# Stack of mixer and gated feed-forward layers on 256 tokens, width 1024

A Trainium2 kernel in raw Bass, and a series of changes to it. Each change is traced through the code, then its result is given.

The kernel records one instruction list per engine in a `Line` object, and `put` attaches semaphore waits for the tokens it is given, then returns a token that counts that engine's signals. Weights arrive as units through four `raw` slots, and `stream_split` turns each into a copy in `whi` (ScalarE) and a residual in `wlo` (VectorE), five slots each. `transposed_to` does the same for activations, into `XTh` and `XTl`, and `turn` does it for the feed-forward hidden values, into `HTh` and `HTl`. `product` and `product_gu` multiply those buffers on TensorE into eight PSUM banks, with `F32R` equal to float32 and only the high parts used. `freed`, `bank_free`, `state["xt_free"]`, `ht_free` and `state["junk"]` carry the tokens that let a buffer be written again.

## The inputs

The reference program's inputs, by name, type and shape:

~~~text
x: float32 [1, 256, 1024]
p: float32 [2, 1, 256, 256]
ffn1_norm: float32 [2, 1024]
ffn1_wi: float32 [2, 1024, 5632]
ffn1_wo: float32 [2, 2816, 1024]
mix_norm: float32 [2, 1024]
w_in: float32 [2, 1024, 4360]
b_igate: float32 [2, 4]
b_fgate: float32 [2, 4]
ml_out_norm: float32 [2, 4, 128]
q_norm: float32 [2, 64]
k_norm: float32 [2, 64]
sinks: float32 [2, 8]
rel_bias: float32 [32, 8]
w_a: float32 [2, 512, 1024]
w_b: float32 [2, 512, 1024]
w_out: float32 [2, 1024, 1024]
ffn2_norm: float32 [2, 1024]
ffn2_wi: float32 [2, 1024, 5632]
ffn2_wo: float32 [2, 2816, 1024]
ple_norm: float32 [2, 1024]
w_ple_gate: float32 [2, 1024, 1024]
w_ple: float32 [2, 256, 1024]
ffn1_norm_2: float32 [2, 1024]
ffn1_w_gate_2: float32 [2, 1024, 2816]
ffn1_w_up_2: float32 [2, 1024, 2816]
ffn1_w_down_2: float32 [2, 2816, 1024]
mix_norm_2: float32 [2, 1024]
w_in_2: float32 [2, 1024, 2304]
conv_dw_2: float32 [2, 31, 256]
conv_dw_bias_2: float32 [2, 256]
conv_ln_gain_2: float32 [2, 256]
conv_ln_bias_2: float32 [2, 256]
pool_w_2: float32 [2, 4, 64, 64]
pool_scale_2: float32 [2, 256]
q_norm_2: float32 [2, 64]
k_norm_2: float32 [2, 64]
lambda_q1_2: float32 [2, 64]
lambda_k1_2: float32 [2, 64]
lambda_q2_2: float32 [2, 64]
lambda_k2_2: float32 [2, 64]
attn_subln_2: float32 [2, 128]
w_out_2: float32 [2, 1024, 1024]
ffn2_norm_2: float32 [2, 1024]
ffn2_w_gate_2: float32 [2, 1024, 2816]
ffn2_w_up_2: float32 [2, 1024, 2816]
ffn2_w_down_2: float32 [2, 2816, 1024]
post_norm_2: float32 [2, 1024]
~~~

## The kernel

This version passes the check below. Parts that the changes do not touch are left out, as marked.

~~~python
import math
from contextlib import ExitStack
import numpy as np
import concourse.bass as bass
from concourse import mybir
F32 = mybir.dt.float32
F32R = mybir.dt.float32
BF16 = mybir.dt.bfloat16
ALU = mybir.AluOpType
ACT = mybir.ActivationFunctionType
AXX = mybir.AxisListType.X
P = 128
D = 1024
S = 256
KD = D // P
FF = 2816
NG = FF // 256
EPS = 1e-6
UC = 1024
NEG = -1.0e30
RAW_SLOTS = 4
W_SLOTS = 5
HT_SLOTS = 4
MIX1 = [("g0", 264), ("sq", 512), ("qk", 512), ("mv", 512), ("mo", 512),
        ("ga0", 512), ("ga1", 512), ("gb0", 512), ("gb1", 512)]
MIX2 = [("conv", 512), ("q", 512), ("k", 512), ("v", 512), ("pool", 256)]
BC1 = [("oln", 512), ("qn", 64), ("kn", 64), ("sink", 8), ("gb", 8)]
BC2 = [("qn", 64), ("kn", 64), ("lng", 256), ("lnb", 256), ("psc", 256), ("subln", 128), ("post", 1024), ("lam", 256)]
def spans(items):
    out, at = {}, 0
    for name, n in items:
        out[name] = (at, at + n)
        at += n
    return out, at
def ffn_order():
    order = [("gu", 0)]
    for g in range(1, NG):
        order += [("gu", g), ("o", g - 1)]
    return order + [("o", NG - 1)]
class Line:
    def __init__(self, sem, serial=False):
        self.sem, self.n, self.prog, self.passed, self.serial = sem, 0, [], {}, serial
    def put(self, call, after=(), inc=True, signal=None):
        need = {}
        if self.serial and self.n:
            after = [after, (self.sem, self.n)]
        for sem, value in flat(after):
            if self.passed.get(sem.name, 0) < value:
                self.passed[sem.name] = value
                need[sem.name] = (sem, value)
        if signal is None and inc:
            self.n += 1
            signal = (self.sem, 1)
        self.prog.append((list(need.values()), call, signal))
        return (self.sem, self.n)
    def run(self, eng):
        for waits, call, signal in self.prog:
            for sem, value in waits:
                eng.wait_ge(sem, value)
            ins = call(eng)
            if signal is not None:
                ins.then_inc(signal[0], signal[1])
def flat(after):
    for x in after:
        if not x:
            continue
        if isinstance(x, tuple):
            yield x
        else:
            yield from flat(x)
def program(nc, d, out):
    ctx = ExitStack()
    with ctx:
        def sb(name, shape, dt=F32):
            return ctx.enter_context(nc.sbuf_tensor(name, shape, dt))
        def sem(name):
            return ctx.enter_context(nc.semaphore(name))
        PE, VE, SE, SP = (Line(sem("s_" + n)) for n in ("pe", "dve", "act", "sp"))
        PO = Line(sem("s_pool"), serial=True)
# ... lines 80 to 83 left out
        HTl = sb("HTl", [P, 2 * HT_SLOTS, S], F32R)
        XTh = sb("XTh", [P, KD, S], F32R)
        XTl = sb("XTl", [P, KD, S], F32R)
        X = sb("X", [P, 2, D])
        junk = sb("junk", [P, D], BF16)
        sbuf_s = sb("sbuf_s", [P, 2, 2, 256])
        sbuf_h = sb("sbuf_h", [P, 2, 2, 256])
        ident = sb("ident", [P, P])
        st = sb("st", [P, 2, 400])
        cst = sb("cst", [P, 4])
        gcol = sb("gcol", [P, 14 * KD])
        pb = [ctx.enter_context(nc.psum_tensor(f"pb{i}", [P, 512], F32)) for i in range(8)]
        bank_free = [[] for _ in range(8)]
        def mm(o, l, r, start, stop, after=(), inc=False):
            return PE.put(lambda e: e.matmul(o, l, r, start=start, stop=stop), after, inc)
        def tr(o, i, after=(), inc=False):
            n = i.shape[0]
            return PE.put(lambda e: e.transpose(o, i, ident[0:n, 0:n]), after, inc)
        def act(o, i, f, after=(), scale=1.0, bias=None, acc=None):
            kw = {"scale": scale}
            if bias is not None:
                kw["bias"] = bias
            if acc is not None:
                kw["accum_out"] = acc
            return SE.put(lambda e: e.activation(o, i, f, **kw), after)
        def tt(o, a, b, op, after=()):
            return VE.put(lambda e: e.tensor_tensor(o, a, b, op), after)
        def stt(o, a, s, b, op0, op1, after=()):
            return VE.put(lambda e: e.scalar_tensor_tensor(out=o, in0=a, scalar=s, in1=b, op0=op0, op1=op1), after)
        def ts(o, a, s1, s2, op0, op1=None, after=()):
            if op1 is None:
                return VE.put(lambda e: e.tensor_scalar(o, a, s1, None, op0), after)
            return VE.put(lambda e: e.tensor_scalar(o, a, s1, s2, op0, op1), after)
        def cp(o, i, after=()):
            return VE.put(lambda e: e.tensor_copy(o, i), after)
        def red(o, i, op, after=()):
            return VE.put(lambda e: e.tensor_reduce(o, i, AXX, op), after)
        def recip(o, i, after=()):
            return VE.put(lambda e: e.reciprocal(o, i), after)
        def p_ts(o, a, s1, s2, op0, op1, after=()):
            return PO.put(lambda e: e.tensor_scalar(o, a, s1, s2, op0, op1), after)
        def p_pow(o, a, b, after=()):
            return PO.put(lambda e: e.tensor_tensor(o, a, b, ALU.pow), after)
        def load(line, dst, src, after=()):
            s = sem(f"s_ld{len(loads)}")
            loads.append(s)
            line.put(lambda e: e.dma_start(dst, src), after, signal=(s, 16))
            return (s, 16)
# ... lines 132 to 137 left out
        def stream_dma(to):
            while at["dma"] < min(to, n_units) and at["dma"] - RAW_SLOTS < at["split"]:
                u = at["dma"]
                c = units[u]
                dst, src = raw[u % RAW_SLOTS][:, 0:c], d["W"][u, :, 0:c]
                after = split_tok[u - RAW_SLOTS] if u >= RAW_SLOTS else ()
                SP.put(lambda e, dst=dst, src=src: e.dma_start(dst, src), after,
                       signal=(raw_sem[u % RAW_SLOTS], 16))
                dma_tok[u] = (raw_sem[u % RAW_SLOTS], 16 * (u // RAW_SLOTS + 1))
                at["dma"] += 1
        def stream_split(to):
            while at["split"] < min(to, n_units):
                u = at["split"]
                if u >= W_SLOTS and u - W_SLOTS not in freed:
                    return
                stream_dma(u + 1)
                c = units[u]
                r, h, l = raw[u % RAW_SLOTS][:, 0:c], whi[u % W_SLOTS][:, 0:c], wlo[u % W_SLOTS][:, 0:c]
                slot = freed.get(u - W_SLOTS)
                th = act(h, r, ACT.Copy, [dma_tok[u], slot])
                tl = tt(l, r, h.bitcast(F32), ALU.subtract, [dma_tok[u], slot, th])
                split_tok[u] = [th, tl]
                at["split"] += 1
                stream_dma(u + 1 + RAW_SLOTS)
        def next_unit():
            u = at["use"]
            at["use"] += 1
            stream_split(u + W_SLOTS - 1)
            assert at["split"] > u
            return u, whi[u % W_SLOTS], wlo[u % W_SLOTS], split_tok[u]
        def product(lh, ll, chunks, ready, ncols, kper, banks, begin=True, end=True):
            done = {}
            nk = len(chunks)
            for k0 in range(0, nk, kper):
                u, h, l, got = next_unit()
                jobs = [(t, b) for b in range(len(banks[0])) for t in range(2)]
                for j, (t, b) in enumerate(jobs):
                    bank, c0, n = banks[t][b]
                    for k in range(k0, k0 + kper):
                        c = chunks[k]
                        wc = (k - k0) * ncols + c0
                        o = pb[bank][:, 0:n]
                        ah, al = lh[:, c, t * P:(t + 1) * P], ll[:, c, t * P:(t + 1) * P]
                        bh, bl = h[:, wc:wc + n], l[:, wc:wc + n]
                        first, last = begin and k == 0, end and k == nk - 1
                        tok = mm(o, ah, bh, first, last, [got, ready(c, t), bank_free[bank] if first else ()], inc=True)
                        fin = j == len(jobs) - 1 and k == k0 + kper - 1
                        if last:
                            done[(t, b)] = tok
                        if fin:
                            freed[u] = tok
            return done
        small = {"set": 0, "at": 0}
        def col(n):
            a = st[:, small["set"], small["at"]:small["at"] + n]
            small["at"] += n
            assert small["at"] <= 400
            return a
        def new_layer():
            small["set"] ^= 1
            small["at"] = 0
        def rstd(ss, n, count, after, extra=None):
            v, r = col(n), col(n)
            a = p_ts(v, ss, 1.0 / count, EPS, ALU.mult, ALU.add, after)
            a = p_pow(r, v, cst[:, 0:1].to_broadcast([P, n]), [a, t_cst])
            if extra is not None:
                r2 = col(n)
                a = p_ts(r2, r, extra, 0.0, ALU.mult, ALU.add, [a])
                r = r2
            return r, a
        t_id = load(SP, ident[:, :], d["ident"])
        t_x = load(SP, X[:, :, :], d["x"])
        t_gcol = load(SP, gcol[:, :], d["gcol"])
        t_cst = PO.put(lambda e: e.memset(cst[:, :], -0.5))
        x_tok = {(t, n): [t_x] for t in range(2) for n in range(2)}
        state = {"xt_free": [], "junk": []}
        def transposed_to(src_of, src_tok, scale_of, banks):
            toks = {}
            for c in range(KD):
                bank = banks[c % len(banks)]
                for t in range(2):
                    k = tr(pb[bank][:, t * P:(t + 1) * P], src_of(t, c),
                           [src_tok(t, c), bank_free[bank], t_id], inc=(t == 1))
                o = pb[bank][:, 0:S]
                g = scale_of(c)
                if g is None:
                    th = act(XTh[:, c, :], o, ACT.Copy, [k, state["xt_free"]])
                    tl = tt(XTl[:, c, :], o, XTh[:, c, :].bitcast(F32), ALU.subtract, [k, th])
                else:
                    th = act(XTh[:, c, :], o, ACT.Copy, [k, state["xt_free"], t_gcol], scale=g)
                    tl = stt(XTl[:, c, :], o, g, XTh[:, c, :].bitcast(F32), ALU.mult, ALU.subtract, [k, th, t_gcol])
                bank_free[bank] = [tl]
                toks[c] = [th, tl]
            return toks
        def norm(which):
            toks = transposed_to(lambda t, c: X[:, t, c * P:(c + 1) * P],
                                 lambda t, c: x_tok[(t, c // 4)],
                                 lambda c: gcol[:, which * KD + c:which * KD + c + 1], [4, 5, 6, 7])
            ss = col(2)
            for t in range(2):
                a = act(junk[:, :], X[:, t, :], ACT.Square, [x_tok[(t, 0)], x_tok[(t, 1)], state["junk"]],
                        acc=ss[:, t:t + 1])
                state["junk"] = [a]
            r, a = rstd(ss, 2, D, [a])
            state["x_read"] = [a, toks[KD - 1]]
            return (lambda c, t: toks[c]), r, a
        def add_to_x(done, factor, banks):
            for n in range(2):
                for t in range(2):
                    b = banks[t][n]
                    xs = X[:, t, n * 512:(n + 1) * 512]
                    tok = stt(xs, pb[b][:, :], factor, xs, ALU.mult, ALU.add, [done[(t, n)], state["x_read"]])
                    bank_free[b] = [tok]
                    x_tok[(t, n)] = [tok]
        OB = [[0, 1], [2, 3]]
        WIDE = [[(OB[t][n], n * 512, 512) for n in range(2)] for t in range(2)]
        ht_free = [[] for _ in range(HT_SLOTS)]
        ht_tok = {}
        sh = {"s": [[], []], "h": [[], []]}
        def ffn(which):
            ready, r, r_tok = norm(which)
            h_tok = {}
            o_done = {}
            def gate_up(g):
                q = g % 2
                b0 = 4 + 2 * q
                banks = [[(b0 + t, 0, 512)] for t in range(2)]
                done = product_gu(g, banks)
                toks = []
                for t in range(2):
                    b = pb[b0 + t]
                    a = act(sbuf_s[:, q, t, :], b[:, 0:256], ACT.Silu, [done[t], r_tok, sh["s"][q]],
                            scale=r[:, t:t + 1])
                    v = stt(sbuf_h[:, q, t, :], b[:, 256:512], r[:, t:t + 1], sbuf_s[:, q, t, :],
                            ALU.mult, ALU.mult, [a, sh["h"][q]])
                    bank_free[b0 + t] = [v]
                    toks.append(v)
                sh["s"][q] = toks
                h_tok[g] = toks
            def product_gu(g, banks):
                done = {}
                for i in range(4):
                    if i == 2 and g >= 1:
                        turn(g - 1)
                    u, h, l, got = next_unit()
                    for t in range(2):
                        bank = banks[t][0][0]
                        o = pb[bank][:, :]
                        for k in (2 * i, 2 * i + 1):
                            ah, al = XTh[:, k, t * P:(t + 1) * P], XTl[:, k, t * P:(t + 1) * P]
                            w0 = (k % 2) * 512
                            tok = mm(o, ah, h[:, w0:w0 + 512], k == 0, k==KD-1,
                               [got, ready(k, t), bank_free[bank] if k == 0 else ()],inc=True)
                            last = k == KD - 1
                            fin = t == 1 and k % 2 == 1
                            if last:
                                done[t] = tok
                            if fin:
                                freed[u] = tok
                                state["xt_free"] = [tok]
                return done
            def turn(g):
                q, slot = g % 2, g % HT_SLOTS
                bank = 4 + 2 * q
                for k in range(2):
                    for t in range(2):
                        p = tr(pb[bank][:, k * S + t * P:k * S + (t + 1) * P], sbuf_h[:, q, t, k * P:(k + 1) * P],
                               [h_tok[g], bank_free[bank]], inc=(k == 1 and t == 1))
                sh["h"][q] = [p]
                hh = HTh[:, 2 * slot:2 * slot + 2, :].rearrange("p k t -> p (k t)")
                hl = HTl[:, 2 * slot:2 * slot + 2, :].rearrange("p k t -> p (k t)")
                th = act(hh, pb[bank][:, :], ACT.Copy, [p, ht_free[slot]])
                tl = tt(hl, pb[bank][:, :], hh.bitcast(F32), ALU.subtract, [p, th, ht_free[slot]])
                bank_free[bank] = [tl]
                ht_tok[slot] = [th, tl]
            def down(g):
                slot = g % HT_SLOTS
                done = product(HTh, HTl, [2 * slot, 2 * slot + 1], lambda c, t: ht_tok[slot], 1024, 1, WIDE,
                               begin=(g == 0), end=(g == NG - 1))
                ht_free[slot] = [freed[at["use"] - 1]]
                o_done.update(done)
            for kind, g in ffn_order():
                if kind == "gu":
                    gate_up(g)
                else:
                    if g == NG - 1:
                        turn(g)
                    down(g)
            add_to_x(o_done, 0.5, OB)
        t_ident_small = t_id
        c1, n1 = spans([("tri", 512), ("eye", 512), ("cmask", 256), ("sel", 512), ("bc", 656), ("bias", 2048),
                        ("pin", 512), ("sq", 1024), ("sqT", 1024), ("kT", 512), ("qk", 1024), ("qkT", 1024),
                        ("vx", 1032), ("E", 1536), ("pr", 3072), ("prT", 3072), ("mo", 1024), ("gab", 4096),
                        ("rows", 512)])
        bc1, _ = spans(BC1)
        bc2, _ = spans(BC2)
        first = ExitStack()
        scr = first.enter_context(nc.sbuf_tensor("scr1", [P, n1], F32))
        PTh = first.enter_context(nc.sbuf_tensor("PTh", [P, 2, S], F32R))
        PTl = first.enter_context(nc.sbuf_tensor("PTl", [P, 2, S], F32R))
        def part(name, **kw):
            a = scr[:, c1[name][0]:c1[name][1]]
            return a.rearrange(kw["form"], **{k: v for k, v in kw.items() if k != "form"}) if kw else a
        tri = part("tri", form="p (s t) -> p s t", s=2)
        eye = part("eye", form="p (s t) -> p s t", s=2)
# ... lines 343 to 345 left out
        def bcp1(name):
            return part("bc")[:, bc1[name][0]:bc1[name][1]]
# ... lines 348 to 357 left out
        for h in range(8):
            k = mm(pb[h][:, 0:384], rbT[0:33, h, :], oh[0:33, :], True, True, [t_rb1, t_rb, t_oh], inc=True)
            v = cp(stage[:, h, :], pb[h][:, 0:384], [k])
            bank_free[h] = [v]
# ... lines 362 to 367 left out
        def headed(a, n):
            return a.rearrange("p (h e) -> p h e", h=n)
        def mixer1(layer):
            ready, r, r_tok = norm(4 * layer + 1)
            fr = state["free1"]
            t_bc = load(PO, part("bc"), d["bc1"][layer:layer + 1, :].to_broadcast([P, 656]), fr)
# ... lines 374 to 383 left out
            E = part("E", form="p (h n) -> p h n", h=4)
# ... lines 385 to 393 left out
            T = {}
            turn_bank = {"n": 0}
            pair = {"n": 0}
            def chain_bank():
                turn_bank["n"] += 1
                return 4 + (turn_bank["n"] - 1) % 4
            def group(ncols):
                b0 = 2 * (pair["n"] % 2)
                pair["n"] += 1
                banks = [[(b0 + t, 0, ncols)] for t in range(2)]
                done = product(XTh, XTl, list(range(KD)), ready, ncols, 2, banks)
                state["xt_free"] = [done[(1, 0)]]
                return b0, done
            def g_small():
                b0, done = group(264)
                T["gz"], T["skv"] = [], []
                for t in range(2):
                    b = pb[b0 + t]
                    v = stt(gz[:, t, :], b[:, 0:8], r[:, t:t + 1], bcp1("gb"), ALU.mult, ALU.add,
                            [done[(t, 0)], r_tok, t_bc])
                    a = act(sbuf_h[:, 0, t, :], b[:, 8:264], ACT.Copy, [v, sh["h"]], scale=r[:, t:t + 1])
                    bank_free[b0 + t] = [a]
                    T["gz"].append(v)
                    T["skv"].append(a)
            def g_copy(dst, key, form=None, on_act=True):
                b0, done = group(512)
                T[key] = []
                for t in range(2):
# ... lines 422 to 424 left out
                    if on_act:
                        a = act(dst(t), src, ACT.Copy, [done[(t, 0)], r_tok, fr], scale=r[:, t:t + 1])
                    else:
                        a = ts(dst(t), src, r[:, t:t + 1], None, ALU.mult, after=[done[(t, 0)], r_tok, fr])
                    bank_free[b0 + t] = [a]
                    T[key].append(a)
            def gates_a():
                f = gz[:, :, 4:8]
                e1, mx, nlf = (col(8).rearrange("p (t n) -> p t n", t=2) for _ in range(3))
                a = act(e1, f, ACT.Abs, [T["gz"]])
                a = act(e1, e1, ACT.Exp, [a], scale=-1.0)
                m = ts(mx, f, -1.0, 0.0, ALU.mult, ALU.max, [T["gz"]])
                v = ts(e1, e1, 1.0, None, ALU.add, after=[a])
                a = act(e1, e1, ACT.Ln, [v])
                T["nlf"] = [tt(nlf, e1, mx, ALU.add, [a, m])]
                T["nlf_ap"] = nlf
            def gates_b():
# ... lines 442 to 445 left out
                for s in range(2):
                    mm(o, gz[:, s, 0:4], eye[:, s, :], s == 0, False, w)
                for s in range(2):
                    k = mm(o, nlf[:, s, :], tri[:, s, :], False, s == 1, inc=(s == 1))
                v = cp(arow, o, [k, fr])
                bank_free[b] = [v]
                T["arow"] = v
                T["mrow"] = VE.put(lambda e: e.tensor_tensor_scan(mrow, arow, arow, 0.0, ALU.max, ALU.max), [v])
            def gates_c():
                nlf = T["nlf_ap"]
                b = chain_bank()
                for t in range(2):
                    for s in range(2):
                        mm(pb[b][:, 4 * t:4 * t + 4], tri[:, s, t * P:(t + 1) * P], nlf[:, s, :], s == 0, s == 1,
                           [T["arow"], T["mrow"], bank_free[b], T["nlf"]])
                for i, row in enumerate((arow, mrow)):
# ... lines 462 to 473 left out
            def qk_norm():
                a = act(tmp, sq, ACT.Square, [T["sq"], sh["s"]])
                ssq, ssk = col(16), col(4)
                v1 = red(ssq, tmp.rearrange("p t (h e) -> p (t h) e", e=64), ALU.add, [a])
                rq, p1 = rstd(ssq, 16, 64, [v1], 0.125)
                a = act(tmp[:, :, 0:128], sk, ACT.Square, [T["skv"], v1])
                v2 = red(ssk.rearrange("p (t g) -> p t g", t=2),
                         tmp[:, :, 0:128].rearrange("p t (g e) -> p t g e", e=64), ALU.add, [a])
# ... lines 482 to 518 left out
            def logits(t):
                nk, j0 = (P, P) if t == 0 else (2 * P, 0)
                pr = pr0 if t == 0 else pr1
                per = 512 // nk
                T[("lg", t)] = []
                for par in range(2):
                    for i0 in range(0, 4, per):
                        b = chain_bank()
                        rows = slice(64 * par, 64 * par + 64)
                        for i in range(i0, i0 + per):
                            g = (2 * i + par) // 4
                            k = mm(pb[b][:, (i - i0) * nk:(i - i0 + 1) * nk], sqT[rows, i, t * P:(t + 1) * P],
                                   kT[rows, g, 0:nk], True, True, [T["kT"], T["sqT"], bank_free[b]],
                                   inc=(i == i0 + per - 1))
                        h0 = 4 * par + i0
# ... lines 534 to 537 left out
            def soft(t):
                pr = pr0 if t == 0 else pr1
                m, nm, den, es, rec = (col(8) for _ in range(5))
                v = red(m, pr, ALU.max, [T[("lg", t)]])
# ... lines 542 to 545 left out
                for h in range(8):
                    a = act(pr[:, h, :], pr[:, h, :], ACT.Exp, [n], bias=nm[:, h:h + 1], acc=den[:, h:h + 1])
                v = tt(den, den, es, ALU.add, [a, es_t])
                T[("rec", t)] = recip(rec, den, [v])
# ... lines 550 to 607 left out
            def decay():
                A = T["a_ap"]
# ... lines 610 to 621 left out
            def scores():
                T["Wt"] = []
                for h in range(4):
                    b = chain_bank()
                    rows = slice(64 * (h % 2), 64 * (h % 2) + 64)
                    q, kk = qkT[rows, h // 2, :], qkT[rows, 2 + h // 2, :]
                    mm(pb[b][:, 0:256], kk[:, 0:P], q, True, True, [T["qkT"], bank_free[b]])
                    k = mm(pb[b][:, 256:384], kk[:, P:2 * P], q[:, P:2 * P], True, True, inc=True)
                    v = tt(E[:, h, :], E[:, h, :], pb[b][:, 0:384], ALU.mult, [k, T["E"]])
                    bank_free[b] = [v]
                    T["Wt"].append(v)
# ... lines 633 to 657 left out
            def recall_norm():
                ss = col(8)
                a = act(tmp, qk, ACT.Square, [T["hA"], T["kd"]])
                v = red(ss, tmp.rearrange("p t (h e) -> p (t h) e", e=128), ALU.add, [a])
                rr, p = rstd(ss, 8, 128, [v])
                T["hA2"] = []
                for t in range(2):
                    h3 = headed(qk[:, t, :], 4)
                    v = tt(h3, h3, rr[:, 4 * t:4 * t + 4].unsqueeze(2).to_broadcast([P, 4, 128]), ALU.mult, [p])
                    v = tt(qk[:, t, :], qk[:, t, :], bcp1("oln"), ALU.mult, [v, t_bc])
                    v = tt(qk[:, t, :], qk[:, t, :], mo[:, t, :], ALU.mult, [v, T["sig_mo"]])
                    T["hA2"].append(v)
            def sigmoids():
                T["sig_mo"] = act(mo, mo, ACT.Sigmoid, [T["mo"]])
                T["sig"] = [act(gab[:, w, :, :], gab[:, w, :, :], ACT.Sigmoid, [T[f"g{w}0"], T[f"g{w}1"]])
                            for w in range(2)]
            def part_turn(src, tok, c_at, key):
                for c0 in (0, 2):
                    b = chain_bank()
# ... lines 677 to 778 left out
        def part2(name, **kw):
            a = scr2[:, c2[name][0]:c2[name][1]]
            return a.rearrange(kw["form"], **{k: v for k, v in kw.items() if k != "form"}) if kw else a
        def bcp2(name):
            return part2("bc")[:, bc2[name][0]:bc2[name][1]]
# ... lines 784 to 792 left out
        def mixer2(layer):
            ready, r, r_tok = norm(8 + 3 * layer + 1)
            fr = state["free2"]
            lam0 = 0.8 - 0.6 * math.exp(-0.3 * layer)
# ... lines 797 to 801 left out
            z = part2("z", form="p (t n) -> p t n", t=2)
            acc = part2("acc", form="p (c t) -> p c t", c=2)
            y = part2("y", form="p (t n) -> p t n", t=2)
            q, k_, v_ = (part2(n, form="p (t n) -> p t n", t=2) for n in ("q", "k", "v"))
# ... lines 806 to 812 left out
            T = {}
            turn_bank = {"n": 0}
            pair = {"n": 0}
            def chain_bank():
                turn_bank["n"] += 1
                return 4 + (turn_bank["n"] - 1) % 4
            def group(ncols, kper=2):
                b0 = 2 * (pair["n"] % 2)
                pair["n"] += 1
                banks = [[(b0 + t, 0, ncols)] for t in range(2)]
                done = product(XTh, XTl, list(range(KD)), ready, ncols, kper, banks)
                state["xt_free"] = [done[(1, 0)]]
                return b0, done
            def g_copy(dst_, key, ncols=512, kper=2):
                b0, done = group(ncols, kper)
                T[key] = []
                for t in range(2):
                    a = act(dst_[:, t, :], pb[b0 + t][:, 0:ncols], ACT.Copy, [done[(t, 0)], r_tok, fr],
                            scale=r[:, t:t + 1])
                    bank_free[b0 + t] = [a]
                    T[key].append(a)
            def lam():
                lr = bcp2("lam").rearrange("p (a b e) -> p a b e", a=2, b=2)
                pl = col(128).rearrange("p (a e) -> p a e", a=2)
                v = tt(pl, lr[:, :, 0, :], lr[:, :, 1, :], ALU.mult, [t_bc])
                s2 = col(2)
                v = red(s2, pl, ALU.add, [v])
                a = act(s2, s2, ACT.Exp, [v])
                nl = col(1)
                v = tt(nl, s2[:, 1:2], s2[:, 0:1], ALU.subtract, [a])
                T["nlam"] = ts(nl, nl, -lam0, None, ALU.add, after=[v])
                T["nlam_ap"] = nl
            def conv_in():
                b0, done = group(512)
                T["z"] = []
                for t in range(2):
                    b = pb[b0 + t]
                    a = act(tmp[:, t, 0:256], b[:, 256:512], ACT.Sigmoid, [done[(t, 0)], r_tok, sh["s"]],
                            scale=r[:, t:t + 1])
                    v = stt(z[:, t, :], b[:, 0:256], r[:, t:t + 1], tmp[:, t, 0:256], ALU.mult, ALU.mult, [a, fr])
                    bank_free[b0 + t] = [v]
                    T["z"].append(v)
            def conv_turn():
                b = chain_bank()
                for c in range(2):
                    for t in range(2):
                        k = tr(pb[b][:, c * S + t * P:c * S + (t + 1) * P], z[:, t, c * P:(c + 1) * P],
                               [T["z"], bank_free[b]], inc=(c == 1 and t == 1))
                a = act(zp[:, :, 15:271], pb[b][:, :].rearrange("p (c t) -> p c t", c=2), ACT.Copy, [k, fr])
                bank_free[b] = [a]
                T["zp"] = [a, z_pad]
            def conv_taps(lo, hi):
                for j in range(lo, hi):
                    for c in range(2):
                        src = zp[:, c, j:j + S]
                        w = cw[:, 31 * c + j:31 * c + j + 1]
                        if j == 0:
                            v = ts(acc[:, c, :], src, w, cw[:, 62 + c:63 + c], ALU.mult, ALU.add,
                                   [T["zp"], t_cw, fr])
                        else:
                            v = stt(acc[:, c, :], src, w, acc[:, c, :], ALU.mult, ALU.add, [T[("acc", c)]])
                        T[("acc", c)] = v
            def conv_back():
                b = chain_bank()
                for t in range(2):
                    for c in range(2):
                        k = tr(pb[b][:, t * S + c * P:t * S + (c + 1) * P], acc[:, c, t * P:(t + 1) * P],
                               [T[("acc", 0)], T[("acc", 1)], bank_free[b]], inc=(c == 1 and t == 1))
                o = pb[b][:, :].rearrange("p (t n) -> p t n", t=2)
                mu, ss = col(2), col(2)
                v = red(mu, o, ALU.add, [k])
                v = ts(mu, mu, 1.0 / 256, None, ALU.mult, after=[v])
# ... lines 885 to 887 left out
                for t in range(2):
                    a = act(tmp[:, t, 0:256], z[:, t, :], ACT.Square, [w], acc=ss[:, t:t + 1])
                rr, p = rstd(ss, 2, 256, [a])
                for t in range(2):
                    v = stt(z[:, t, :], z[:, t, :], rr[:, t:t + 1], bcp2("lng"), ALU.mult, ALU.mult, [p, t_bc])
                    v = tt(z[:, t, :], z[:, t, :], bcp2("lnb"), ALU.add, [v])
                T["y_conv"] = act(y[:, :, 0:256], z, ACT.Silu, [v, fr])
            def pool():
                T["dT"] = []
                for g0 in (0, 2):
                    b = chain_bank()
                    for g in (g0, g0 + 1):
                        for s in range(2):
                            k = mm(pb[b][0:64, (g - g0) * S:(g - g0 + 1) * S], up[:, s, g * 64:(g + 1) * 64],
                                   Pg[:, g, s, :], s == 0, s == 1, [T["up"], t_pg, bank_free[b]],
                                   inc=(g == g0 + 1 and s == 1))
                    a = act(dT[0:64, g0:g0 + 2, :].rearrange("p g t -> p (g t)"), pb[b][0:64, :], ACT.Copy, [k, fr])
                    bank_free[b] = [a]
                    T["dT"].append(a)
            def pool_out():
                b = chain_bank()
                for t in range(2):
                    for g in range(4):
                        k = mm(pb[b][:, t * S + g * 64:t * S + (g + 1) * 64], dT[0:64, g, t * P:(t + 1) * P],
                               wg[0:64, g, :], True, True, [T["dT"], t_wg, bank_free[b]], inc=(t == 1 and g == 3))
                v = tt(y[:, :, 256:512], pb[b][:, :].rearrange("p (t n) -> p t n", t=2),
                       bcp2("psc").unsqueeze(1).to_broadcast([P, 2, 256]), ALU.mult, [k, t_bc, fr])
                bank_free[b] = [v]
                T["y_pool"] = v
            def head_norm(src, key, gain, extra, buf, wait):
                ss = col(16)
                a = act(buf, src, ACT.Square, [T[key], wait])
                v = red(ss, buf.rearrange("p t (h e) -> p (t h) e", e=64), ALU.add, [a])
                rr, p = rstd(ss, 16, 64, [v], extra)
                T[key + "2"] = []
                for t in range(2):
                    s3 = headed(src[:, t, :], 8)
                    w = tt(s3, s3, rr[:, 8 * t:8 * t + 8].unsqueeze(2).to_broadcast([P, 8, 64]), ALU.mult, [p])
                    w = tt(s3, s3, bcp2(gain).unsqueeze(1).to_broadcast([P, 8, 64]), ALU.mult, [w, t_bc])
                    T[key + "2"].append(w)
                return v
# ... lines 929 to 940 left out
            def logits(t):
                T[("lg", t)] = []
                for c in range(2):
                    rows = slice(64 * c, 64 * c + 64)
                    for h0 in (0, 2):
                        b = chain_bank()
                        for h in (h0, h0 + 1):
                            k = mm(pb[b][:, (h - h0) * S:(h - h0 + 1) * S], qT[rows, h, t * P:(t + 1) * P],
                                   kT[rows, h, :], True, True, [T["qT"], T["kT"], bank_free[b]], inc=(h == h0 + 1))
                        for h in (h0, h0 + 1):
                            v = stt(pr[:, t, 4 * c + h, :], dst[:, t, :], -slopes[h],
# ... lines 952 to 954 left out
            def soft(t):
# ... lines 956 to 958 left out
                for i in range(8):
                    a = act(pr[:, t, i, :], pr[:, t, i, :], ACT.Exp, [n], bias=m[:, i:i + 1], acc=den[:, i:i + 1])
                v = recip(rec, den, [a])
                v = ts(rec[:, 4:8], rec[:, 4:8], T["nlam_ap"], None, ALU.mult, after=[v, T["nlam"]])
# ... lines 963 to 968 left out
            def a_turn(t):
                T[("aT", t)] = []
                for h0 in (0, 2):
                    b = chain_bank()
                    for i, (h, s) in enumerate([(h, s) for h in (h0, h0 + 1) for s in range(2)]):
                        k = tr(pb[b][:, i * P:(i + 1) * P], pr[:, t, h, s * P:(s + 1) * P],
                               [T[("a", t)], bank_free[b]], inc=(i == 3))
                    a = act(aT[:, t, (h0 // 2) * 512:(h0 // 2 + 1) * 512], pb[b][:, :], ACT.Copy, [k, fr])
                    bank_free[b] = [a]
                    T[("aT", t)].append(a)
            def attend(t):
                b = chain_bank()
                for h in range(4):
                    for s in range(2):
                        k = mm(pb[b][:, h * P:(h + 1) * P], aT[:, t, (2 * h + s) * P:(2 * h + s + 1) * P],
                               v_[:, s, h * P:(h + 1) * P], s == 0, s == 1, [T[("aT", t)], T["v"], bank_free[b]],
                               inc=(h == 3 and s == 1))
                ss = col(4)
                a = act(tmp2[:, t, :], pb[b][:, :], ACT.Square, [k, T["k_sq"], T["q_sq"]])
                v = red(ss, headed(tmp2[:, t, :], 4), ALU.add, [a])
                rr, p = rstd(ss, 4, 128, [v], 1.0 - lam0)
                o = headed(y[:, t, 512:1024], 4)
                v = tt(o, headed(pb[b][:, :], 4), rr.unsqueeze(2).to_broadcast([P, 4, 128]), ALU.mult, [p, a, fr])
                bank_free[b] = [v]
                T[("y_attn", t)] = tt(o, o, bcp2("subln").unsqueeze(1).to_broadcast([P, 4, 128]), ALU.mult, [v, t_bc])
            lam()
            g_copy(q, "q")
            T["q_sq"] = head_norm(q, "q", "qn", 0.125, tmp2, sh["h"])
            g_copy(k_, "k")
            head_turn(q, "q", qT)
            T["k_sq"] = head_norm(k_, "k", "kn", None, tmp2, T["q_sq"])
            conv_in()
            head_turn(k_, "k", kT)
            conv_turn()
            g_copy(v_, "v")
            logits(0)
            soft(0)
            g_copy(up, "up", 256, 4)
            logits(1)
            conv_taps(0, 31)
            pool()
            a_turn(0)
            soft(1)
            pool_out()
            attend(0)
            conv_back()
            a_turn(1)
            attend(1)
            def y_tok(t, c):
                if c < 2:
                    return T["y_conv"]
                return T["y_pool"] if c < 4 else T[("y_attn", t)]
            toks = transposed_to(lambda t, c: y[:, t, c * P:(c + 1) * P], y_tok, lambda c: None, [4, 5, 6, 7])
            done = product(XTh, XTl, list(range(KD)), lambda c, t: toks[c], 1024, 1, WIDE)
            state["xt_free"] = [freed[at["use"] - 1]]
            add_to_x(done, 1.0, OB)
            last = [T["y_conv"], T["y_pool"], T[("y_attn", 0)], T[("y_attn", 1)]]
            sh["s"] = [last, last]
            sh["h"] = [last, last]
            state["free2"] = [x_tok[(1, 1)], toks[KD - 1], last]
        def post(layer):
            ss = col(2)
            for t in range(2):
                a = act(junk[:, :], X[:, t, :], ACT.Square, [x_tok[(t, 0)], x_tok[(t, 1)], state["junk"]],
                        acc=ss[:, t:t + 1])
                state["junk"] = [a]
            rr, p = rstd(ss, 2, D, [a])
            for t in range(2):
                v = stt(X[:, t, :], X[:, t, :], rr[:, t:t + 1], bcp2("post"), ALU.mult, ALU.mult, [p])
                x_tok[(t, 0)] = x_tok[(t, 1)] = [v]
            state["free2"] = [state["free2"], v]
        for layer in range(2):
            new_layer()
            ffn(8 + 3 * layer)
            mixer2(layer)
            ffn(8 + 3 * layer + 2)
            post(layer)
        s_out = sem("s_out")
        for t in range(2):
            SP.put(lambda e, t=t: e.dma_start(out[t * P:(t + 1) * P, :], X[:, t, :]), [x_tok[(t, 0)]],
                   signal=(s_out, 16))
        assert at["use"] == n_units
        block = ctx.enter_context(nc.Block())
        @block.tensor
        def _(eng):
            PE.run(eng)
        @block.vector
        def _(eng):
            VE.run(eng)
        @block.scalar
        def _(eng):
            SE.run(eng)
        @block.gpsimd
        def _(eng):
            PO.run(eng)
        @block.sync
        def _(eng):
            SP.run(eng)
            eng.wait_ge(s_out, 32)
def bucket(dist):
    half = 16
    dd = np.maximum(dist, 0)
    large = half + (np.log(np.maximum(dd, 1) / half) / np.log(128 / half) * half).astype(np.int32)
    return np.where(dd < half, dd, np.minimum(large, 31)).astype(np.int32)
def constants():
    f = np.float32
    i = np.arange(S)
    ident = np.eye(P, dtype=f)
# ... lines 1077 to 1100 left out
def layout(a):
    units = []
    def rows(w, c0, c1, k0, n):
        return w[k0 * P:(k0 + n) * P, c0:c1].reshape(n, P, c1 - c0).transpose(1, 0, 2)
    def group(w, kper):
        for k0 in range(0, w.shape[0] // P, kper):
            units.append(rows(w, 0, w.shape[1], k0, kper).reshape(P, -1))
    def ffn(wg, wu, wo):
        for kind, g in ffn_order():
            if kind == "gu":
                for k0 in range(0, KD, 2):
                    u = np.stack([rows(wg, 256 * g, 256 * g + 256, k0, 2), rows(wu, 256 * g, 256 * g + 256, k0, 2)], 2)
                    units.append(u.reshape(P, -1))
            else:
                group(wo[256 * g:256 * g + 256], 1)
    for i in range(2):
# ... lines 1117 to 1146 left out
    W = np.zeros((len(units), P, UC), np.float32)
# ... lines 1148 to 1150 left out
def kernel(**inputs):
# ... lines 1152 to 1155 left out
    def columns(v):
        return v.reshape(KD, P).T
    W, cols = layout(a)
    gains = []
# ... lines 1160 to 1172 left out
    arrays.update(
        W=W,
# ... lines 1175 to 1181 left out
    arrays = {k: np.ascontiguousarray(v) for k, v in arrays.items()}
    nc = bacc.Bacc("TRN2", target_bir_lowering=False, num_devices=1)
    d = {k: nc.dram_tensor("in_" + k, v.shape, F32, kind="ExternalInput").ap() for k, v in arrays.items()}
    d["scratch"] = nc.dram_tensor("scratch", (8, P, 384), F32, kind="Internal").ap()
    d["cols"] = cols
    out = nc.dram_tensor("out_0", (S, D), F32, kind="ExternalOutput").ap()
# ... lines 1188 to 1191 left out
~~~

## The check

Each version is built for the chip and then run in the instruction-level simulator with its race detector on. The run must end, and the outputs must be finite and agree with the reference within bounds. A version can fail by a data race (a PSUM bank conflict among them), a semaphore race, a deadlock, NaN or inf, wrong values, a read of memory that it has not written, or a refusal by the build. The simulator fills memory that was never written with NaN and refuses most reads of bytes that still belong to an earlier tile.

## Change 1, to the kernel above

~~~diff
--- before.py
+++ after.py
@@ -286,10 +286,12 @@
                         for k in (2 * i, 2 * i + 1):
                             ah, al = XTh[:, k, t * P:(t + 1) * P], XTl[:, k, t * P:(t + 1) * P]
                             w0 = (k % 2) * 512
-                            tok = mm(o, ah, h[:, w0:w0 + 512], k == 0, k==KD-1,
-                               [got, ready(k, t), bank_free[bank] if k == 0 else ()],inc=True)
+                            mm(o, ah, h[:, w0:w0 + 512], k == 0, False,
+                               [got, ready(k, t), bank_free[bank] if k == 0 else ()])
+                            mm(o, ah, l[:, w0:w0 + 512], False, False)
                             last = k == KD - 1
                             fin = t == 1 and k % 2 == 1
+                            tok = mm(o, al, h[:, w0:w0 + 512], False, last, inc=last or fin)
                             if last:
                                 done[t] = tok
                             if fin:
~~~

The change makes `product_gu` accumulate three matmuls per chunk, adding the terms with `l` and `al`, and signals only on the `last` or `fin` matmul. Two things are to be checked: whether the waits on `got` and `ready(k, t)` cover the writes of `wlo` and `XTl`, and whether the tokens in `freed[u]`, `done[t]` and `state["xt_free"]` stand for the final matmul that reads each buffer.

`got` is `split_tok[u]`, set to `[th, tl]`: `th` is the ScalarE write of `whi` and `tl` the VectorE write of `wlo`. `ready(k, t)` returns `toks[k]`, also `[th, tl]`, for `XTh` and `XTl`. The first matmul of each chunk carries both, and the two after it stand behind those waits on the same queue. Both low operands are therefore written before they are read. With `F32R` still float32, they hold only what a float32 copy lost, so the added terms do not disturb the sum.

Each unit now issues 2 × 2 × 3 = 12 matmuls. `fin` holds at `t == 1` and odd `k`, and `last` at `k == 7`, so the matmuls of one `g` signal five times. `product_gu` sets `done[t]` only under `last`, and `freed[u]` and `state["xt_free"]` only under `fin`; each of those matmuls has `inc=last or fin` true. The TensorE page of the Trainium skill says matmuls complete in program order, so each token follows every earlier read. The next `wlo` write waits on `slot`, taken from `freed`, and the next `XTl` write waits on `th`, which itself waits on `state["xt_free"]`.

Verdict: it passes the check.

Result: the version passed the check.

## Change 2, on top of change 1

This one passes the check and is taken as given; a later change starts from it.

~~~diff
--- before.py
+++ after.py
@@ -4,7 +4,7 @@
 import concourse.bass as bass
 from concourse import mybir
 F32 = mybir.dt.float32
-F32R = mybir.dt.float32
+F32R = mybir.dt.float32r
 BF16 = mybir.dt.bfloat16
 ALU = mybir.AluOpType
 ACT = mybir.ActivationFunctionType
@@ -180,8 +180,10 @@
                         ah, al = lh[:, c, t * P:(t + 1) * P], ll[:, c, t * P:(t + 1) * P]
                         bh, bl = h[:, wc:wc + n], l[:, wc:wc + n]
                         first, last = begin and k == 0, end and k == nk - 1
-                        tok = mm(o, ah, bh, first, last, [got, ready(c, t), bank_free[bank] if first else ()], inc=True)
+                        mm(o, ah, bh, first, False, [got, ready(c, t), bank_free[bank] if first else ()])
+                        mm(o, ah, bl, False, False)
                         fin = j == len(jobs) - 1 and k == k0 + kper - 1
+                        tok = mm(o, al, bh, False, last, inc=last or fin)
                         if last:
                             done[(t, b)] = tok
                         if fin:
~~~

## Change 3, on top of change 2

~~~diff
--- before.py
+++ after.py
@@ -212,7 +212,7 @@
         t_gcol = load(SP, gcol[:, :], d["gcol"])
         t_cst = PO.put(lambda e: e.memset(cst[:, :], -0.5))
         x_tok = {(t, n): [t_x] for t in range(2) for n in range(2)}
-        state = {"xt_free": [], "junk": []}
+        state = {"xt_free": []}
         def transposed_to(src_of, src_tok, scale_of, banks):
             toks = {}
             for c in range(KD):
@@ -237,9 +237,7 @@
                                  lambda c: gcol[:, which * KD + c:which * KD + c + 1], [4, 5, 6, 7])
             ss = col(2)
             for t in range(2):
-                a = act(junk[:, :], X[:, t, :], ACT.Square, [x_tok[(t, 0)], x_tok[(t, 1)], state["junk"]],
-                        acc=ss[:, t:t + 1])
-                state["junk"] = [a]
+                a = act(junk[:, :], X[:, t, :], ACT.Square, [x_tok[(t, 0)], x_tok[(t, 1)]], acc=ss[:, t:t + 1])
             r, a = rstd(ss, 2, D, [a])
             state["x_read"] = [a, toks[KD - 1]]
             return (lambda c, t: toks[c]), r, a
@@ -1033,9 +1031,7 @@
         def post(layer):
             ss = col(2)
             for t in range(2):
-                a = act(junk[:, :], X[:, t, :], ACT.Square, [x_tok[(t, 0)], x_tok[(t, 1)], state["junk"]],
-                        acc=ss[:, t:t + 1])
-                state["junk"] = [a]
+                a = act(junk[:, :], X[:, t, :], ACT.Square, [x_tok[(t, 0)], x_tok[(t, 1)]], acc=ss[:, t:t + 1])
             rr, p = rstd(ss, 2, D, [a])
             for t in range(2):
                 v = stt(X[:, t, :], X[:, t, :], rr[:, t:t + 1], bcp2("post"), ALU.mult, ALU.mult, [p])
~~~

The change removes the `junk` entry of `state` and the waits on it from the `ACT.Square` activations in `norm` and `post`. Two things are to be checked: whether the two writes of `junk` within one loop over `t` are ordered as the race detector requires, and whether the waits on `x_tok` order the writes of `junk` in one call after those of the call before.

The first `norm` call finds `[t_x]` in all four entries of `x_tok`. Its Square for `t = 0` waits on that load; `put` records the value in `passed`, so the Square for `t = 1` needs no wait at all. Before them ScalarE issued eight copies to `XTh`, and the copy for `c = 7` waits on transposes that waited for `tl` of `c = 3`. That chain reaches back only to the copy for `c = 3`, and `SE` is not a `serial` line. The two writes of the same 1024 columns of `junk` are unordered, and the detector rejects the second. Every printed use of `junk` is an output, so no number on a chip would change.

Between calls the order holds: `rstd` waits on the second Square, the next writes of `X` wait on `rstd`, in `post` directly and elsewhere through `state["x_read"]`, as in `add_to_x`, and the next Square waits on the resulting `x_tok`. `post` has the same unordered pair, its waits being on two `stt` that depend on neither Square. The pair in `norm` is met first because `post` follows `ffn` in its layer.

Verdict: it fails with a data race.

Result: the version failed with a data race.

~~~text
RaceCondition: Single-core race (core 0)
WRITE(junk) without proper synchronization with prior op WRITE(junk) which is Activation instruction #9, but this WRITE is only synchronized with Activation instructions through #4.
Prior Instruction I-15890 : ACT Activation wait:S[s_ld1]>=16 out=[dt.bfloat16@junk_set:[[1024, 128], [1, 1024]], dt.float32@st_set+400:[[800, 128], [1, 1]]] in=[dt.float32@X_set:[[2048, 128], [1, 1024]], 0, 1, 0] func=ActivationFunctionType.Square  update:S[s_act]++1
Current Instruction I-15891 : ACT Activation out=[dt.bfloat16@junk_set:[[1024, 128], [1, 1024]], dt.float32@st_set+401:[[800, 128], [1, 1]]] in=[dt.float32@X_set+1024:[[2048, 128], [1, 1024]], 0, 1, 0] func=ActivationFunctionType.Square  update:S[s_act]++1
~~~

## Change 4, to the kernel above

~~~diff
--- before.py
+++ after.py
@@ -180,8 +180,10 @@
                         ah, al = lh[:, c, t * P:(t + 1) * P], ll[:, c, t * P:(t + 1) * P]
                         bh, bl = h[:, wc:wc + n], l[:, wc:wc + n]
                         first, last = begin and k == 0, end and k == nk - 1
-                        tok = mm(o, ah, bh, first, last, [got, ready(c, t), bank_free[bank] if first else ()], inc=True)
+                        mm(o, ah, bh, first, False, [got, ready(c, t), bank_free[bank] if first else ()])
+                        mm(o, ah, bl, False, False)
                         fin = j == len(jobs) - 1 and k == k0 + kper - 1
+                        tok = mm(o, al, bh, False, last, inc=last or fin)
                         if last:
                             done[(t, b)] = tok
                         if fin:
~~~

The change makes `product` accumulate three matmuls per chunk, adding the terms with `bl` and `al`, and signals only on the `last` or `fin` one. Two things are to be checked: whether `freed[u]` and `done[(t, b)]` receive tokens that follow the last read of `whi`, `wlo` and the left operands, and whether `got` and `ready(c, t)` cover the writes behind `bl` and `al`.

A unit with `kper` 2 and one bank per `t` now issues 2 jobs × 2 chunks × 3 = 12 matmuls. `fin` marks the last job's last chunk, and `inc=last or fin` makes its third matmul signal; `freed[u]` takes that token. `done[(t, b)]` is set only under `last`, which signals too. TensorE completes matmuls in program order, so each token follows the unit's or output's earlier reads. `group` sets `state["xt_free"]` from `done[(1, 0)]`, its final matmul, and `down` sets `ht_free[slot]` from the last unit's `freed`. The next writes of `whi` and `wlo` both wait on `slot`, `HTl` waits on `ht_free[slot]`, and `XTl` waits on `th`, which waits on `state["xt_free"]`.

`got` is `[th, tl]` of `stream_split`, so it covers `wlo` as well as `whi`. In the printed calls `ready(c, t)` is `toks[c]` or `ht_tok[slot]`, each a `[th, tl]` pair covering the low buffer. The first matmul of a chunk carries both, ahead of the reads of `bl` and `al`. With float32 buffers the low parts are only what the copy lost, so the sums stay true.

Verdict: it passes the check.

Result: the version passed the check.
